# Reassignment of early first-block attention units between VectorE and TensorE for the probability transposes, with the matching slot-reuse waits

A Trainium2 kernel in raw Bass, reviewed for correctness before it was run.

## The reference

~~~python
import jax, jax.numpy as jnp
from jax import lax
import numpy as np
D_MODEL = 1024
BATCH = 1
SEQ = 512
DEPTH = 1
GRID_W = 64
NA_WIDTH = D_MODEL // 2
NA_HEADS = 8
NA_HEAD_DIM = NA_WIDTH // NA_HEADS
WIN_ROWS_MAX = 8
WIN_COLS = 16
POOL_WIDTH = D_MODEL - NA_WIDTH
POOL_WINDOWS = (2, 4, 8, 16)
POOL_GROUPS = len(POOL_WINDOWS)
POOL_GROUP_DIM = POOL_WIDTH // POOL_GROUPS
MIX_WIDTH = NA_WIDTH + POOL_WIDTH
IN_WIDTH = 3 * NA_WIDTH + POOL_WIDTH
D_FF = -(-8 * D_MODEL // (3 * 256)) * 256
EPS = 1e-6
def rms_norm(x, g):
    xf = x.astype(jnp.float32)
    y = xf * lax.rsqrt(jnp.mean(xf * xf, axis=-1, keepdims=True) + EPS)
    return (y * g.astype(jnp.float32)).astype(x.dtype)
def neighbourhood_attention(q, k, v, rpb):
    B, T, H, Dh = q.shape
    rows = T // GRID_W
    wr = min(WIN_ROWS_MAX, rows)
    q = q.reshape(B, rows, GRID_W, H, Dh)
    k = k.reshape(B, rows, GRID_W, H, Dh)
    v = v.reshape(B, rows, GRID_W, H, Dh)
    row_start = jnp.clip(jnp.arange(rows) - wr // 2, 0, rows - wr)
    cols = jnp.arange(GRID_W)
    col_idx = jnp.clip(cols - WIN_COLS // 2, 0, GRID_W - WIN_COLS)[:, None] + jnp.arange(WIN_COLS)
    col_rel = col_idx - cols[:, None] + (WIN_COLS - 1)
    rpb_cols = rpb.astype(jnp.float32)[:, :, col_rel]
    scale = Dh ** -0.5
    def one_row(r):
        rs = row_start[r]
        kb = lax.dynamic_slice_in_dim(k, rs, wr, axis=1)
        vb = lax.dynamic_slice_in_dim(v, rs, wr, axis=1)
        kg = kb[:, :, col_idx]
        vg = vb[:, :, col_idx]
        qr = lax.dynamic_index_in_dim(q, r, axis=1, keepdims=False)
        row_rel = rs + jnp.arange(wr) - r + (WIN_ROWS_MAX - 1)
        bias = jnp.transpose(rpb_cols[:, row_rel], (0, 2, 1, 3))
        s = jnp.einsum('bqhd,bwqkhd->bhqwk', qr, kg,
                       preferred_element_type=jnp.float32) * scale + bias[None]
        p = jax.nn.softmax(s.reshape(B, H, GRID_W, wr * WIN_COLS), axis=-1)
        p = p.reshape(B, H, GRID_W, wr, WIN_COLS).astype(v.dtype)
        return jnp.einsum('bhqwk,bwqkhd->bqhd', p, vg)
    out = lax.map(one_row, jnp.arange(rows))
    return jnp.moveaxis(out, 0, 1).reshape(B, T, H * Dh)
def multiscale_pool(u, w_pool, pool_scale):
    B, T, C = u.shape
    uf = u.astype(jnp.float32)
    csum = jnp.concatenate([jnp.zeros((B, 1, C), jnp.float32), jnp.cumsum(uf, axis=1)], axis=1)
    t = jnp.arange(T)
    outs = []
    for g, w in enumerate(POOL_WINDOWS):
        sl = slice(g * POOL_GROUP_DIM, (g + 1) * POOL_GROUP_DIM)
        lo = jnp.clip(t - w // 2, 0, T)
        hi = jnp.clip(t + w // 2, 0, T)
        cg = csum[:, :, sl]
        mean = (cg[:, hi] - cg[:, lo]) / (hi - lo).astype(jnp.float32)[:, None]
        outs.append(mean - uf[:, :, sl])
    d = jnp.stack(outs, axis=2).astype(u.dtype)
    y = jnp.einsum('btgc,gcd->btgd', d, w_pool).reshape(B, T, C)
    return y * pool_scale
def first_inputs(seed: int = 0) -> dict:
    key = jax.random.key(seed)
    ks = jax.random.split(key, 14)
    f32 = jnp.float32
    nrm = lambda k, shape, fan_in: jax.random.normal(k, shape, f32) * fan_in ** -0.5
    gain = lambda k, shape: 1.0 + 0.02 * jax.random.normal(k, shape, f32)
    return {
        "x": jax.random.normal(ks[0], (BATCH, SEQ, D_MODEL), f32),
        "norm1_g": gain(ks[1], (DEPTH, D_MODEL)),
        "w_in": nrm(ks[2], (DEPTH, D_MODEL, IN_WIDTH), D_MODEL),
        "q_norm_g": gain(ks[3], (DEPTH, NA_HEAD_DIM)),
        "k_norm_g": gain(ks[4], (DEPTH, NA_HEAD_DIM)),
        "rpb": 0.1 * jax.random.normal(ks[5], (DEPTH, NA_HEADS, 2 * WIN_ROWS_MAX - 1, 2 * WIN_COLS - 1), f32),
        "w_pool": nrm(ks[6], (DEPTH, POOL_GROUPS, POOL_GROUP_DIM, POOL_GROUP_DIM), POOL_GROUP_DIM),
        "pool_scale": gain(ks[7], (DEPTH, POOL_WIDTH)),
        "w_out": nrm(ks[8], (DEPTH, MIX_WIDTH, D_MODEL), MIX_WIDTH),
        "norm2_g": gain(ks[9], (DEPTH, D_MODEL)),
        "w_gate": nrm(ks[10], (DEPTH, D_MODEL, D_FF), D_MODEL),
        "w_up": nrm(ks[11], (DEPTH, D_MODEL, D_FF), D_MODEL),
        "w_down": nrm(ks[12], (DEPTH, D_FF, D_MODEL), D_FF),
    }
def first_block(x, norm1_g, w_in, q_norm_g, k_norm_g, rpb, w_pool, pool_scale, w_out,
              norm2_g, w_gate, w_up, w_down):
    B, T, _ = x.shape
    for l in range(DEPTH):
        h = rms_norm(x, norm1_g[l])
        proj = h @ w_in[l]
        q = proj[..., :NA_WIDTH].reshape(B, T, NA_HEADS, NA_HEAD_DIM)
        k = proj[..., NA_WIDTH:2 * NA_WIDTH].reshape(B, T, NA_HEADS, NA_HEAD_DIM)
        v = proj[..., 2 * NA_WIDTH:3 * NA_WIDTH].reshape(B, T, NA_HEADS, NA_HEAD_DIM)
        u = proj[..., 3 * NA_WIDTH:]
        q = rms_norm(q, q_norm_g[l])
        k = rms_norm(k, k_norm_g[l])
        a = neighbourhood_attention(q, k, v, rpb[l])
        p = multiscale_pool(u, w_pool[l], pool_scale[l])
        x = x + jnp.concatenate([a, p], axis=-1) @ w_out[l]
        h2 = rms_norm(x, norm2_g[l])
        x = x + (jax.nn.silu(h2 @ w_gate[l]) * (h2 @ w_up[l])) @ w_down[l]
    return x
HEAD_DIM = 64
N_HEADS = 8
N_KV_HEADS = 2
GROUP = N_HEADS // N_KV_HEADS
WINDOW = 128
BLOCK = 128
ATTN_SCALE = HEAD_DIM ** -0.5
ATTN_WIDTH = N_HEADS * HEAD_DIM
KV_WIDTH = N_KV_HEADS * HEAD_DIM
CONV_GROUPS = 8
CONV_WIDTH = CONV_GROUPS * 64
CONV_K = 3
IN_WIDTH_2 = ATTN_WIDTH + 2 * KV_WIDTH + 3 * CONV_WIDTH + 2 * D_MODEL
D_FF_2 = 2816
FFN_CONV_K = 3
NORM_EPS = 1e-5
def rms_norm_2(x, g):
    xf = x.astype(jnp.float32)
    y = xf * lax.rsqrt(jnp.mean(xf * xf, axis=-1, keepdims=True) + NORM_EPS)
    return (y * g.astype(jnp.float32)).astype(x.dtype)
def causal_depthwise_conv(x, w):
    k_width, ch = w.shape
    return lax.conv_general_dilated(
        x, w[:, None, :].astype(x.dtype), window_strides=(1,), padding=((k_width - 1, 0),),
        dimension_numbers=("NWC", "WIO", "NWC"), feature_group_count=ch)
def sliding_window_attention(q, k, v, sinks):
    b, s, _ = q.shape
    nb = s // BLOCK
    q = q.reshape(b, nb, BLOCK, N_KV_HEADS, GROUP, HEAD_DIM)
    k = k.reshape(b, nb, BLOCK, N_KV_HEADS, HEAD_DIM)
    v = v.reshape(b, nb, BLOCK, N_KV_HEADS, HEAD_DIM)
    def with_prev(t):
        prev = jnp.pad(t, ((0, 0), (1, 0), (0, 0), (0, 0), (0, 0)))[:, :-1]
        return jnp.concatenate([prev, t], axis=2)
    kw, vw = with_prev(k), with_prev(v)
    scores = jnp.einsum("bnqhgd,bnkhd->bnhgqk", q, kw).astype(jnp.float32) * ATTN_SCALE
    qi = jnp.arange(BLOCK)[:, None]
    kj = jnp.arange(2 * BLOCK)[None, :]
    dist = qi + BLOCK - kj
    band = (dist >= 0) & (dist < WINDOW)
    real = (jnp.arange(nb)[:, None, None] > 0) | (kj[None] >= BLOCK)
    mask = band[None] & real
    scores = jnp.where(mask[None, :, None, None], scores, -jnp.inf)
    sink = jnp.broadcast_to(sinks.astype(jnp.float32).reshape(1, 1, N_KV_HEADS, GROUP, 1, 1),
                            scores.shape[:-1] + (1,))
    probs = jax.nn.softmax(jnp.concatenate([scores, sink], axis=-1), axis=-1)[..., :-1]
    out = jnp.einsum("bnhgqk,bnkhd->bnqhgd", probs.astype(v.dtype), vw)
    return out.reshape(b, s, ATTN_WIDTH)
def second_inputs(seed: int = 0) -> dict:
    key = jax.random.key(seed)
    ks = jax.random.split(key, 16)
    f32 = jnp.float32
    def nrm(k, shape, scale):
        return jax.random.normal(k, shape, f32) * scale
    return {
        "x": nrm(ks[0], (BATCH, SEQ, D_MODEL), 1.0),
        "mix_norm": 1.0 + nrm(ks[1], (DEPTH, D_MODEL), 0.02),
        "w_in": nrm(ks[2], (DEPTH, D_MODEL, IN_WIDTH_2), D_MODEL ** -0.5),
        "b_in": nrm(ks[3], (DEPTH, IN_WIDTH_2), 0.02),
        "sinks": nrm(ks[4], (DEPTH, N_HEADS), 0.5),
        "conv_w": nrm(ks[5], (DEPTH, CONV_K, CONV_WIDTH), CONV_K ** -0.5),
        "w_attn_branch": nrm(ks[6], (DEPTH, ATTN_WIDTH, D_MODEL), ATTN_WIDTH ** -0.5),
        "w_conv_branch": nrm(ks[7], (DEPTH, CONV_WIDTH, D_MODEL), CONV_WIDTH ** -0.5),
        "w_out": nrm(ks[8], (DEPTH, D_MODEL, D_MODEL), D_MODEL ** -0.5),
        "ffn_norm": 1.0 + nrm(ks[9], (DEPTH, D_MODEL), 0.02),
        "w_up": nrm(ks[10], (DEPTH, D_MODEL, 2 * D_FF_2), D_MODEL ** -0.5),
        "ffn_conv_w": nrm(ks[11], (DEPTH, FFN_CONV_K, 2 * D_FF_2), FFN_CONV_K ** -0.5),
        "w_down": nrm(ks[12], (DEPTH, D_FF_2, D_MODEL), D_FF_2 ** -0.5),
        "final_norm": 1.0 + nrm(ks[13], (D_MODEL,), 0.02),
    }
def second_block(x, mix_norm, w_in, b_in, sinks, conv_w, w_attn_branch, w_conv_branch, w_out,
              ffn_norm, w_up, ffn_conv_w, w_down, final_norm):
    h = x
    splits = np.cumsum([ATTN_WIDTH, KV_WIDTH, KV_WIDTH, CONV_WIDTH, CONV_WIDTH, CONV_WIDTH, D_MODEL])
    for l in range(DEPTH):
        xn = rms_norm_2(h, mix_norm[l])
        proj = jnp.einsum("bsd,dp->bsp", xn, w_in[l]) + b_in[l]
        q, k, v, cb, cc, cx, ga, gc = jnp.split(proj, splits, axis=-1)
        attn = sliding_window_attention(q, k, v, sinks[l])
        conv = cb * causal_depthwise_conv(cc * cx, conv_w[l])
        merged = (jax.nn.sigmoid(ga) * jnp.einsum("bsc,cd->bsd", attn, w_attn_branch[l])
                  + jax.nn.sigmoid(gc) * jnp.einsum("bsc,cd->bsd", conv, w_conv_branch[l]))
        h = h + jnp.einsum("bsd,de->bse", merged, w_out[l])
        hn = rms_norm_2(h, ffn_norm[l])
        up = causal_depthwise_conv(jnp.einsum("bsd,df->bsf", hn, w_up[l]), ffn_conv_w[l])
        gate, val = jnp.split(up, 2, axis=-1)
        h = h + jnp.einsum("bsf,fd->bsd", jax.nn.silu(gate) * val, w_down[l])
    return rms_norm_2(h, final_norm)
def setup_inputs(seed=0):
    out = dict(first_inputs(seed))
    for name, value in second_inputs(seed + 1).items():
        if name != "x":
            out[name + "_2"] = value
    return out
def reference(
    x, norm1_g, w_in, q_norm_g, k_norm_g, rpb, w_pool, pool_scale, w_out, norm2_g, w_gate, w_up,
    w_down, mix_norm_2, w_in_2, b_in_2, sinks_2, conv_w_2, w_attn_branch_2, w_conv_branch_2,
    w_out_2, ffn_norm_2, w_up_2, ffn_conv_w_2, w_down_2, final_norm_2,
):
    x = first_block(
        x, norm1_g, w_in, q_norm_g, k_norm_g, rpb, w_pool, pool_scale, w_out, norm2_g, w_gate,
        w_up, w_down,
    )
    return second_block(
        x, mix_norm_2, w_in_2, b_in_2, sinks_2, conv_w_2, w_attn_branch_2, w_conv_branch_2,
        w_out_2, ffn_norm_2, w_up_2, ffn_conv_w_2, w_down_2, final_norm_2,
    )
_drawn_inputs = setup_inputs
def setup_inputs(seed=0):
    import zlib
    import numpy as np
    out = dict(_drawn_inputs(seed))
    spreads = {}
    factors = {'norm1_g': 3.579,
     'q_norm_g': 8.0,
     'k_norm_g': 8.0,
     'rpb': 5.164,
     'pool_scale': 4.05,
     'norm2_g': 3.542,
     'mix_norm_2': 3.828,
     'b_in_2': 3.375,
     'sinks_2': 64.0,
     'ffn_norm_2': 23.24,
     'final_norm_2': 7.721}
    for name, (base, spread) in spreads.items():
        noise = np.random.default_rng([zlib.crc32(name.encode()), seed]).standard_normal(out[name].shape)
        drawn = base * np.exp(spread * noise) if base else spread * noise
        out[name] = __import__('jax').numpy.asarray(drawn.astype(out[name].dtype))
    for name, factor in factors.items():
        out[name] = (out[name] * factor).astype(out[name].dtype)
    return out
~~~

## The kernel before

This version passed the check below.

Parts that the change does not touch are left out, as marked.

~~~python
from contextlib import ExitStack
import concourse.bass as bass
from concourse import mybir
ALU = mybir.AluOpType
ACT = mybir.ActivationFunctionType
F32 = mybir.dt.float32
F32R = mybir.dt.float32r
AX_X = mybir.AxisListType.X
P = 128
MASKED = -1e30
def two_blocks(
    nc, x, norm1_g, w_in, q_norm_g, k_norm_g, rpb, w_pool, pool_scale, w_out, norm2_g, w_gate, w_up,
    w_down, mix_norm_2, w_in_2, b_in_2, sinks_2, conv_w_2, w_attn_branch_2, w_conv_branch_2,
    w_out_2, ffn_norm_2, w_up_2, ffn_conv_w_2, w_down_2, final_norm_2, out,
):
    T, D = x.shape[1], x.shape[2]
    KC = D // P
    NT = T // P
    F = w_gate.shape[2]
    FC = F // P
    assert (T, D, F, w_up_2.shape[2]) == (512, 1024, 2816, 2 * F)
    HALF = KC * P
    GROUPS = [(g, min(KC, FC - g)) for g in range(0, FC, KC)]
    HEADS, HD = 8, 64
    GRID = 64
    ROWS = T // GRID
    RB, CB = rpb.shape[2], rpb.shape[3]
    UNITS = 16
    QUARTERS = 4
    QC = KC // QUARTERS
# ... lines 31 to 33 left out
    FFN_PANELS = FC + len(GROUPS) * D // 256
# ... lines 35 to 38 left out
    PANELS = FFN2 + FFN_PANELS
    with ExitStack() as ctx:
        def sb(name, shape, dt=F32):
            return ctx.enter_context(nc.sbuf_tensor(name, shape, dt))
        def sem(name):
            return ctx.enter_context(nc.semaphore(name))
        ps = ctx.enter_context(nc.psum_tensor("ps", [P, 8, 512], F32))
# ... lines 46 to 55 left out
        sq_sum = sb("sq_sum", [P, T])
        sq = sb("sq", [P, 2, T])
        ident = sb("ident", [P, P])
        ones = sb("ones", [P, P])
# ... lines 60 to 84 left out
        V_ROWS = [0, 0, 0]
# ... lines 86 to 96 left out
        Q_ROW = V_ROWS[0]
        V_ROWS[0] += 2
        taps = ffn_conv_w_2[0].rearrange("t (r c) -> t r c", c=P)
        FR = 2 * FC
# ... lines 101 to 103 left out
        NV = sum(V_ROWS)
# ... lines 105 to 111 left out
        bias = mid[:, 6144:10240]
        p1 = mid[:, 10240:11264].rearrange("p (b s) -> p b s", b=2)
        pt1 = mid[:, 11264:12288].rearrange("p (b s) -> p b s", b=2)
        PAD = 8
        U = T + 2 * PAD
# ... lines 117 to 120 left out
        BR = 256
        BIAS_ROWS = [(c, 0, (ROWS - 1) * CB + 24) if c < 8 else (c, 8, (ROWS - 1) * CB + 23) for c in range(16)]
# ... lines 123 to 136 left out
        CZ = T + 4
# ... lines 138 to 199 left out
        inv_ready = sem("inv_ready")
        probs_ready = sem("probs_ready")
        probs_turned = sem("probs_turned")
        pt_ready = sem("pt_ready")
        pv_done = sem("pv_done")
        heads_hi = sem("heads_hi")
        heads_ready = sem("heads_ready")
# ... lines 207 to 243 left out
        WARM_FIRST, WARM_NEXT = 6, 4
        def first_cols(q, m):
            return slice(m * HALF + q * QC * P, m * HALF + (q + 1) * QC * P)
        def low_of(t):
            return t.bitcast(F32)
        def bank(n, m):
            return ps[:, (2 * (n % 2) if n >= 0 else 6) + m, :]
        def static(n):
            return isinstance(n, int)
        def ffn_plan(base):
            plan, n = [], base
            for f0, nf in GROUPS:
                plan.append((n, n + nf, f0, nf))
                n += nf + D // 256
            return plan
        def squares_before(r):
            return NT + KC * (r - 1) if r else 0
        SPAN = UNITS + 3
        def beside(first, count, units):
            steps = [(n, m, k) for n in range(first, first + count) for m in range(2)
                     for k in range(0, KC, 2)]
            cut = [len(steps) * u // units for u in range(units + 1)]
            return [steps[a:b] for a, b in zip(cut, cut[1:])] + [[] for _ in range(SPAN - units)]
        IN1_ORDER = (0, 2, 4, 1, 3, 5, 6, 7)
        QK = [("qk"[c % 2], c // 2) for c in range(8)]
        HALF_QK = len(QK) // 2
        def qk_panel(c):
            return (0, 1, 3, 4)[2 * (c // 4) + c % 2]
        def qk_block(c):
            return c // 2 % 2
        def qk_chunk(c):
            name, i = QK[c]
            return (q1 if name == "q" else k1)[:, i, :]
        def qk_bank(c):
            return ps[:, 4 + c if c < HALF_QK else 4 + c % 2, :]
        steps1 = [s for steps in beside(IN1 + 3, 5, 1) for s in steps][KC // 2:]
        BESIDE1 = []
        for count in (4, 4, 4, 3, 3, 3, 3, 2, 2, 2, 2, 2, 2, 0, 0, 0, 0, 0, 0):
            BESIDE1.append(steps1[:count])
            steps1 = steps1[count:]
        assert not steps1
        def v_bank(a):
            return ps[:, 6 + a, :] if a < 2 else bank(5, a - 2)
        Q_TAKE_AT, K_TAKE_AT, SUMS_QK_AT, ROOTS_AT, INVERT_AT = 1, 3, 4, 5, 5
        SPREAD_AT, NORM_AT = {6: (4, 5), 8: (6, 7)}, {7: (4, 5), 9: (6, 7)}
        V_TURN_AT, V_TAKE_AT = {0: (0, 1), 7: (2, 3)}, 6
        V_COPY_AT = {1: (0, 1), 8: (2, 3)}
        SUMS_AT = {8: (0, (0,)), 9: (1, (0, 1)), 11: (2, (0,)), 12: (2, (1, 2)),
                   13: (3, (0,)), 14: (3, (1, 2)), 15: (3, (3,))}
        MEANS_AT, POOL_AT = {9: 0, 10: 1, 13: 2, 16: 3}, {10: 0, 11: 1, 14: 2, 17: 3}
        OUT1_AT = {13: 0, 14: 4, 15: 1, 16: 5, 17: 2, 18: 6}
        AFTER = 2
        BESIDE2 = beside(IN2 + 4, 5, SPAN) + [[] for _ in range(AFTER)]
        IN2_ORDER = (0, 1, 2, 3, 5, 7, 6, 8, 4)
        CONV_PART = {IN2 + 3: (0, 0), IN2 + 4: (1, 0), IN2 + 5: (2, 0),
                     IN2 + 6: (1, 1), IN2 + 7: (2, 1), IN2 + 8: (0, 1)}
        def ends(part):
            return [u for u, steps in enumerate(BESIDE2) for n, m, k in steps
                    if CONV_PART[n][0] == part and k == KC - 2]
        CX_END, CB_END = ends(2), [0, 0] + ends(0)
        CONV_AT = [(x + 1, x + 2, max(x + 3, y + 1), max(x + 3, y + 1) + 1) for x, y in zip(CX_END, CB_END)]
        def probs(p, u):
            return p[:, u % 4, :] if u % 4 < 2 else sq[:, u % 4 - 2, :]
        DVE_TURNS = (2, 4)
        def by_pe(u):
            return u - u % 2 not in DVE_TURNS
        def pe_turns(u):
            return sum(by_pe(v) for v in range(u))
        def unit1(u):
            return 2 * (u // 4) + u % 2, ((3, 0), (1, 2))[u // 2 % 2]
        def keys1(b):
            return (b - 1, b) if b else (0, 3)
        def unit2(u):
            return 2 * (u // 4) + u % 2, ((0, 1), (2, 3))[u // 2 % 2]
        assert (PANELS - 1) % 2 == 0
        LAST = PANELS - D // 256
        def y_bank(t, half):
            return ps[:, 4 * (1 - half) + t, :]
        def y_half(half):
            return slice(512 * half, 512 * half + 512)
        Y_PARTS = ((0, slice(0, 512)), (1, slice(0, 256)), (1, slice(256, 512)))
        def inner(ap):
            return ap.rearrange("p (w x) -> p w x", x=GRID)[:, :, 8:56].rearrange("p w (b c) -> p b w c", c=16)
        def border(ap):
            return ap.rearrange("p (w e c) -> p w e c", e=8, c=8)[:, :, 0:8:7, :]
        def rows_up(ap, dim):
            dims = [list(d) for d in ap.ap]
            offset = ap.offset + (ROWS - 1) * dims[dim][0]
            dims[dim][0] = -dims[dim][0]
            return bass.AP(ap.tensor, offset, dims)
        def inner_q(ap):
            return rows_up(ap[:, P:T].rearrange("p (b c w) -> p b w c", b=3, c=16), 2)
        def border_q(ap):
            return rows_up(ap[:, 0:P].rearrange("p (e c w) -> p w e c", e=2, c=8), 1)
        def by_chunk(ap):
            return ap.rearrange("p (w j c) -> p j w c", j=4, c=16)
        def twice(ap):
            return bass.AP(ap.tensor, ap.offset, [list(ap.ap[0]), [0, 2], list(ap.ap[-1])])
        block = ctx.enter_context(nc.Block())
        @block.sync
        def _(sp):
            def load_x(q):
                c = slice(q * QC * P, (q + 1) * QC * P)
                sp.dma_start(x_in[:, :, c], x[0, :, c].rearrange("(t p) c -> p t c", p=P)).then_inc(x_landed[q], 16)
            def load(n, s, srcs, chunks=KC):
                for m, src in enumerate(srcs):
                    if not static(n) or n >= 2:
                        sp.wait_ge(w_lo_ready, 2 * n + m - 3)
                    sp.dma_start(
                        w_stage[:, s, m * HALF:(m + 1) * HALF].rearrange("p (k c) -> p k c", c=P)[:, 0:chunks, :],
                        src.rearrange("(k p) c -> p k c", p=P)).then_inc(w_landed[s][m], 16)
            def cols(w, c):
                return w[:, bass.ds(c, P)]
            def load_pairs(n0, panels, w, c0):
                with sp.Fori(0, panels // 2) as i:
                    for j in range(2):
                        c = c0 + i * 512 + j * 256
                        load(n0 + 2 * i + j, (n0 + j) % 2, [cols(w, c), cols(w, c + P)],
                             w.shape[0] // P)
            def load_ffn(base, w_g, w_u, up0, w_d):
                for n0, nd, f0, nf in ffn_plan(base):
                    with sp.Fori(0, nf // 2) as i:
                        for j in range(2):
                            c = i * 256 + (f0 + j) * P
                            load(n0 + 2 * i + j, (n0 + j) % 2, [cols(w_g, c), cols(w_u, c + up0)])
                    load_pairs(nd, D // 256, w_d[f0 * P:(f0 + nf) * P, :], 0)
            def load_first(q, signals):
                for m in range(2):
# ... lines 372 to 423 left out
        def _(pool):
# ... lines 425 to 459 left out
            low_part(2, 0)
            pool.wait_ge(bias_landed, 16 * len(BIAS_ROWS))
            pool.wait_ge(sq_added, NT)
            for h in range(HEADS // 2):
# ... lines 464 to 490 left out
        def _(act):
# ... lines 492 to 496 left out
            def high_part(n, s, m, read=None):
                act.wait_ge(w_landed[s][m], 8 * n - 8 * s + 16)
                if read is not None:
                    act.wait_ge(mm_done, 2 * read + m + 1)
                elif not static(n) or n >= 2:
                    act.wait_ge(mm_done, 2 * n + m - 3)
                c = slice(m * HALF, (m + 1) * HALF)
                act.activation(w_hi[:, s, c], w_stage[:, s, c], ACT.Copy).then_inc(w_hi_ready, 1)
            def ahead(n, s, blocks=(0, 1)):
                if not static(n) or n + 2 < PANELS:
                    for m in blocks:
                        high_part(n + 2, s, m)
            def norm_chunk(r, m, par, gain):
                act.activation(chunk(h_hi, m), chunk(xT, m), ACT.Copy, scale=col(gain, m)).then_inc(x_scaled, 1)
                if r or m >= 2:
                    wait_apart(sq_added, squares_before(r) + m - 1)
                act.activation(sq[:, par, :], chunk(xT, m), ACT.Square).then_inc(x_squared, 1)
            def norm_root(r):
                act.wait_ge(norm_summed, r + 1)
# ... lines 516 to 565 left out
            def exps(u, p):
                act.wait_ge(scores_read, u + 1)
                for i in range(2):
                    q = probs(p, u)[:, i * 256:(i + 1) * 256]
                    act.activation(q, q, ACT.Exp, scale=-1.0, bias=neg_max[:, u % 2, i:i + 1],
                                   accum_out=exp_sum[:, u % 2, i:i + 1]).then_inc(exp_done, 1)
            def copy_pt(u, pt):
                act.wait_ge(probs_turned, pe_turns(u + 1))
                if u >= 2:
                    act.wait_ge(pv_done, u - 1)
                act.activation(pt[:, u % 2, :], ps[:, 6, :], ACT.Copy).then_inc(pt_ready, 1)
            for u in range(SPAN):
                if u == UNITS - 1:
                    copy_pt(u - 2, pt1)
                if u < UNITS:
                    exps(u, p1)
                if u == Q_TAKE_AT:
                    for c in (4, 6):
# ... lines 584 to 587 left out
                if u == ROOTS_AT:
                    qk_roots(1)
                if 2 <= u < UNITS + 2 and u != UNITS - 1 and by_pe(u - 2):
                    copy_pt(u - 2, pt1)
                if u == ROOTS_AT + 1:
                    root_high(1)
                if u >= 6 and u % 4 == 2:
                    a = (u - 6) // 4
                    act.wait_ge(pv_done, 4 * a + 4)
                    act.activation(inner(chunk(g_hi, a)), inner_q(ps[:, 7, :]), ACT.Copy)
                    act.activation(border(chunk(g_hi, a)), border_q(ps[:, 7, :]), ACT.Copy).then_inc(heads_hi, 1)
# ... lines 599 to 617 left out
            def ffn(base, r, second):
                done = FC if second else 0
                for gi, (n0, nd, f0, nf) in enumerate(ffn_plan(base)):
                    if gi == 0:
                        norm_root(r)
                    with act.Fori(0, nf // 2) as i:
                        for j in range(2):
# ... lines 625 to 640 left out
                            act.activation(chunk(g_hi, 2 * i + j), up, ACT.Copy).then_inc(f_hi, 1)
                    if gi < len(GROUPS) - 1:
                        with act.Fori(0, 2) as i:
                            for j in range(2):
                                ahead(nd + 2 * i + j, (nd + j) % 2)
                    elif not second:
                        update_norm(nd, 2, "mix")
            update_norm(OUT1, 1, "norm2")
# ... lines 649 to 659 left out
            for u in range(SPAN + AFTER):
# ... lines 661 to 667 left out
                if u >= 6 and u % 4 == 2:
                    a = (u - 6) // 4
                    act.wait_ge(pv_done, UNITS + 4 * a + 4)
                    act.activation(chunk(g_hi, a), ps[:, 7, :], ACT.Copy).then_inc(heads_hi, 1)
                for c, at in enumerate(CONV_AT):
# ... lines 673 to 685 left out
            def gate_pair(m, behind=2, n=None):
                for e in range(2):
                    if n is not None:
                        ahead(n, (MIX2 + 1) % 2, [e])
                    wait_apart(evacuated, 2 * MIX2 + 4 * m + behind + 1 + e)
# ... lines 691 to 739 left out
        def _(dve):
# ... lines 741 to 743 left out
            def add_squares(r, m, squares):
                dve.wait_ge(x_squared, squares_before(r) + m + 1)
                if not static(m) or m:
                    dve.wait_ge(sq_added, squares_before(r) + m)
                dve.wait_ge(sum_cleared, r)
# ... lines 749 to 754 left out
            def norm_low(r, m, par, gain):
                x_low(r, m, gain)
                add_squares(r, m, sq[:, par, :])
            def norm_factor(r):
                dve.wait_ge(norm_rooted, r + 1)
# ... lines 760 to 782 left out
            def x_take(m):
                dve.wait_ge(x_turned, m + 1)
                dve.tensor_copy(chunk(xT, m), ps[:, m % 4, :]).then_inc(x_ready, 1)
            def x_low_of_bank(m):
                dve.wait_ge(x_scaled, m + 1)
                dve.scalar_tensor_tensor(chunk(h_lo, m), ps[:, m % 4, :], col("norm1", m),
                                         low_of(chunk(h_hi, m)), ALU.mult, ALU.subtract)\
                   .then_inc(h_ready, 1)
            for q in range(QUARTERS):
                for m in range(QC * q, QC * q + QC):
                    x_take(m)
                for m in range(QC * q, QC * q + QC):
                    x_low_of_bank(m)
            for t in range(NT):
                dve.wait_ge(x_squared, t + 1)
                dve.tensor_scalar(sq_sum[:, t * P:(t + 1) * P], ident[:, :], x_sq[:, t:t + 1], None,
                                  ALU.mult).then_inc(sq_added, 1)
            norm_factor(0)
            def q_take(c):
                n, m = qk_panel(c), qk_block(c)
                dve.wait_ge(mm_done, 2 * n + m + 1)
                b = bank(n or -1, m)
                dve.tensor_tensor(inner_q(qk_chunk(c)), inner(b), inner(rs[:, :]), ALU.mult)
                dve.tensor_tensor(border_q(qk_chunk(c)), border(b), border(rs[:, :]),
                                  ALU.mult).then_inc(evacuated, 1)
            def k_take(c):
                take_in(qk_panel(c), qk_block(c), qk_panel(c), qk_chunk(c))
            def qk_invert(half):
                dve.wait_ge(qk_rooted, half + 1)
                dve.reciprocal(qk_root[:, :], qk_root[:, :]).then_inc(qk_inverted, 1)
            def root_low(half):
                dve.wait_ge(qk_high, half + 1)
                dve.tensor_tensor(qk_parts[1], qk_root[:, :], low_of(qk_parts[0]), ALU.subtract).then_inc(qk_low, 1)
            def qk_norm(c):
                dve.wait_ge(qk_spread, c + 1)
                dve.scalar_tensor_tensor(qk_chunk(c), qk_chunk(c), col(QK[c][0]), qk_bank(c),
                                         ALU.mult, ALU.mult).then_inc(qk_ready, 1)
            def v_take(n, m):
                if n == 5:
                    dve.wait_ge(v_turned, m + 1)
                dve.wait_ge(mm_done, 2 * n + m + 1)
                dve.tensor_tensor(v_t[:, m, 0:T].rearrange("p (j w c) -> p j w c", j=4, c=16),
                                  by_chunk(bank(n, m)), by_chunk(rs[:, :]), ALU.mult).then_inc(evacuated, 1)
            def v_copy(a):
                dve.wait_ge(v_turned, a + 1)
                dve.tensor_copy(v1[:, :, a * P:(a + 1) * P],
                                v_bank(a).rearrange("p (j c) -> p j c", j=4)).then_inc(v_ready, 1)
            def normalise(u, p):
                i = u % 2
                dve.wait_ge(exp_done, 2 * u + 2)
                total = exp_sum[:, i, :]
                if u >= UNITS:
                    dve.wait_ge(sink_done, u - UNITS + 1)
                    dve.tensor_tensor(exp_all[:, i, :], total, exp_sink[:, i, :], ALU.add).then_inc(sum_ready, 1)
                    dve.wait_ge(sum_ready, u - UNITS + 1)
                    total = exp_all[:, i, :]
                dve.reciprocal(inv_sum[:, i, :], total).then_inc(inv_ready, 1)
                dve.wait_ge(inv_ready, u + 1)
                for b in range(2):
                    q = probs(p, u)[:, b * 256:(b + 1) * 256]
                    ins = dve.tensor_scalar(q, q, inv_sum[:, i, b:b + 1], None, ALU.mult)
                ins.then_inc(probs_ready, 1)
            def turn_pair(u, p, pt):
                dve.wait_ge(probs_ready, u + 2)
                dve.wait_ge(pv_done, u)
                both = p[:, 0:2, :] if u % 4 == 0 else sq[:, :, :]
                for i in range(4):
                    for j in range(4):
                        rows, cols = (t.rearrange("p b (n c) -> p (b n) c", c=P) for t in
                                      (both[32 * i:32 * i + 32, :, :], pt[32 * j:32 * j + 32, :, :]))
                        ins = dve.transpose(cols[:, :, 32 * i:32 * i + 32], rows[:, :, 32 * j:32 * j + 32])
                ins.then_inc(pt_ready, 2)
            def negated_scores(u, p, tables, factor, bound):
                for i, table in enumerate(tables):
                    c = slice(i * 256, (i + 1) * 256)
                    ins = dve.tensor_tensor_reduce(
                        out=probs(p, u)[:, c], in0=ps[:, 4 + u % 2, c], in1=table, scale=-factor,
                        scalar=bound, op0=ALU.add, op1=ALU.min, accum_out=neg_max[:, u % 2, i:i + 1])
                ins.then_inc(scores_read, 1)
            for c in (0, 2):
                q_take(c)
            for c in (1, 3):
                k_take(c)
            v_take(2, 0)
            dve.wait_ge(vec_turned, 1)
            dve.tensor_copy(vec[:, KC:NV], ps[:, 5, KC:NV]).then_inc(vec_ready, 1)
            dve.wait_ge(vec_ready, 1)
            qk_invert(0)
            root_low(0)
            v_take(2, 1)
            for c in range(HALF_QK):
                qk_norm(c)
            dve.wait_ge(bias_ready, HEADS)
            def pool_sums(g, doublings):
                m = g % 2
                body = u_pad[:, m, PAD:PAD + T]
                if 0 in doublings:
                    n = IN1 + 6 + g // 2
                    if g >= 2:
                        dve.wait_ge(pool_mm, g - 1)
                    take_in(n, m, n, body)
                    dve.wait_ge(evacuated, 2 * n + m + 1)
                for k in doublings:
                    d = 1 << k
                    src, n_in = (win[:, (k - 1) % 2, :], U - d + 1) if k else (u_pad[:, m, :], U)
                    if k:
                        dve.wait_ge(win_step, steps_before(g) + k)
                    dve.tensor_tensor(win[:, k % 2, 0:n_in - d], src[:, 0:n_in - d], src[:, d:n_in],
                                      ALU.add).then_inc(win_step, 1)
            def pool_means(g):
                m = g % 2
                body = u_pad[:, m, PAD:PAD + T]
                w = 1 << g
                sums = win[:, m, PAD - w:PAD - w + T]
                def ends(ap):
                    return ap.rearrange("p (b x) -> p b x", x=8)[:, 0:64:63, :]
                dve.wait_ge(win_step, steps_before(g) + g + 1)
                dve.tensor_tensor(edge[:, m, :, :], ends(sums), inv_edge[:, g, :, :], ALU.mult).then_inc(win_step, 1)
                dve.wait_ge(win_step, steps_before(g) + g + 2)
                dve.tensor_tensor(ends(body), edge[:, m, :, :], ends(body), ALU.subtract).then_inc(win_step, 1)
                mid_part = slice(8, T - 8)
                dve.scalar_tensor_tensor(body[:, mid_part], sums[:, mid_part], 0.5 / w, body[:, mid_part],
                                         ALU.mult, ALU.subtract).then_inc(pool_in, 1)
            def steps_before(g):
                return sum(3 + i for i in range(g))
            for u in range(SPAN + 1):
                if u < UNITS:
                    h, bs = unit1(u)
                    dve.wait_ge(scores_done, u + 1)
                    if u >= 4:
                        dve.wait_ge(probs_turned, pe_turns(u - 3))
                    at = [bias[:, (2 * h + s) * 256:(2 * h + s + 1) * 256] for s in range(2)]
                    negated_scores(u, p1, [at[b == 0] for b in bs], 1.0, -4 * MASKED)
                for a in V_COPY_AT.get(u, ()):
                    v_copy(a)
                if u == min(SUMS_AT):
                    dve.memset(u_pad[:, :, 0:PAD], 0.0)
                    dve.memset(u_pad[:, :, PAD + T:U], 0.0).then_inc(pads_cleared, 1)
                    dve.wait_ge(pads_cleared, 1)
                    dve.wait_ge(edge_ready, 1)
                if u >= 7 and u % 4 == 3:
                    a = (u - 7) // 4
                    dve.wait_ge(heads_hi, a + 1)
                    dve.tensor_tensor(inner(chunk(g_lo, a)), inner_q(ps[:, 7, :]),
                                      inner(low_of(chunk(g_hi, a))), ALU.subtract)
                    dve.tensor_tensor(border(chunk(g_lo, a)), border_q(ps[:, 7, :]),
                                      border(low_of(chunk(g_hi, a))), ALU.subtract).then_inc(heads_ready, 1)
                if 1 <= u <= UNITS:
                    normalise(u - 1, p1)
                if u - 2 in DVE_TURNS:
                    turn_pair(u - 2, p1, pt1)
                if u == INVERT_AT:
                    qk_invert(1)
                for c in NORM_AT.get(u, ()):
                    qk_norm(c)
                if u == Q_TAKE_AT:
                    for c in (4, 6):
                        q_take(c)
                if u == K_TAKE_AT:
                    for c in (5, 7):
                        k_take(c)
                if u == V_TAKE_AT:
                    dve.memset(sq_sum[:, :], 0.0).then_inc(sum_cleared, 1)
                    for m in range(2):
                        v_take(5, m)
                    root_low(1)
                if u in MEANS_AT:
                    pool_means(MEANS_AT[u])
                if u in SUMS_AT:
                    pool_sums(*SUMS_AT[u])
                if u - 1 in POOL_AT:
                    g = POOL_AT[u - 1]
                    dve.wait_ge(pool_hi, g + 1)
                    dve.scalar_tensor_tensor(chunk(g_lo, 4 + g), ps[:, g, :], col("pool", g),
                                             low_of(chunk(g_hi, 4 + g)), ALU.mult, ALU.subtract)\
                       .then_inc(pool_ready, 1)
            dve.tensor_scalar(neg_sink[:, :], sink[:, :], -1.0, None, ALU.mult).then_inc(sink_ready, 1)
            dve.wait_ge(sink_ready, 1)
            def update(n, e, par, m):
                dve.wait_ge(mm_done, 2 * n + e + 1)
                dve.tensor_tensor(chunk(xT, m), chunk(xT, m), bank(par, e), ALU.add).then_inc(evacuated, 1)
            def update_norm(n0, r, gain):
                with dve.Fori(0, 2) as i:
                    for j in range(2):
                        n = n0 + 2 * i + j
                        for e in range(2):
                            update(n, e, n0 + j, 4 * i + 2 * j + e)
                        for e in range(2):
                            dve.wait_ge(evacuated, 2 * n + e + 1)
                            norm_low(r, 4 * i + 2 * j + e, e, gain)
                dve.wait_ge(sum_high, r)
                dve.tensor_tensor(sum_parts[1], sq_sum[:, :], low_of(sum_parts[0]), ALU.subtract).then_inc(sum_low, 1)
            def ffn(base, r, second):
                done = FC if second else 0
                norm_factor(r)
                for gi, (n0, nd, f0, nf) in enumerate(ffn_plan(base)):
                    with dve.Fori(0, nf // 2) as i:
                        for j in range(2):
                            n = n0 + 2 * i + j
                            f = done + f0 + j + 2 * i
                            off = 2 if second else 0
                            for e in range(2):
                                take_in(n, e, n0 + j, f_in[:, 2 * e + j, off:off + T])
                            if second:
                                c = f0 + j + 2 * i
                                for tap in range(2):
                                    for e in range(2):
                                        o = f_cv[:, 2 * e + j, :]
                                        if tap:
                                            dve.wait_ge(f_tap_vec, 4 * (f - FC) + e + 1)
                                        else:
                                            dve.wait_ge(evacuated, 2 * n + e + 1)
                                            dve.wait_ge(f_tap_act, 2 * (f - FC) + e + 1)
                                        dve.scalar_tensor_tensor(
                                            o, f_in[:, 2 * e + j, 1 - tap:1 - tap + T],
                                            col(f"fconv{1 - tap}", c + FC * e), o, ALU.mult, ALU.add)\
                                           .then_inc(f_tap_vec, 1)
                                dve.wait_ge(f_tap_vec, 4 * (f - FC) + 4)
                            else:
                                dve.wait_ge(evacuated, 2 * n + 2)
                            t = f_cv if second else f_in
                            gate, up = t[:, j, 0:T], t[:, 2 + j, 0:T]
                            dve.wait_ge(f_silu, f + 1)
                            dve.tensor_tensor(up, gate, up, ALU.mult).then_inc(f_prod, 1)
                            dve.wait_ge(f_hi, f + 1)
                            dve.tensor_tensor(chunk(g_lo, 2 * i + j), up, low_of(chunk(g_hi, 2 * i + j)),
                                              ALU.subtract).then_inc(f_ready, 1)
                    if gi < len(GROUPS) - 1:
                        with dve.Fori(0, 2) as i:
                            for j in range(2):
                                for e in range(2):
                                    update(nd + 2 * i + j, e, nd + j, 4 * i + 2 * j + e)
                    elif not second:
                        update_norm(nd, 2, "mix")
            update_norm(OUT1, 1, "norm2")
# ... lines 1018 to 1138 left out
        def _(pe):
# ... lines 1140 to 1149 left out
            def open_block(n, m):
                pe.wait_ge(w_lo_ready, 2 * n + m + 1)
                if not static(n) or n >= 2:
                    pe.wait_ge(evacuated, 2 * n + m - 3)
            def of(hi, lo):
                return lambda m, k: (hi[:, k * T:(k + 1) * T], lo[:, k * T:(k + 1) * T])
            H, G = of(h_hi, h_lo), of(g_hi, g_lo)
            def panel(n, par, operands, ready=None, base=0, order=range(KC)):
                order = list(order)
                for blocks in ([(0, 1)] if ready is not None else [(0,), (1,)]):
                    for m in blocks:
                        open_block(n, m)
                    for a, k in enumerate(order):
                        if ready is not None:
                            pe.wait_ge(ready, base + k + 1)
                        step(par % 2, blocks, k, operands, a == 0, a == len(order) - 1)
            def busy(count):
                for _ in range(count):
# ... lines 1168 to 1255 left out
            block(2, 0)
            pe.wait_ge(vec_landed, 16 * (len(vec_loads) + 4))
            at = 0
            for tile, rows in enumerate(V_ROWS):
# ... lines 1260 to 1267 left out
            def turn_probs(u, p):
                if not by_pe(u):
                    return
                pe.wait_ge(probs_ready, u + 1)
                if u:
                    pe.wait_ge(pt_ready, u)
                for j in range(4):
                    ins = pe.transpose(ps[:, 6, j * P:(j + 1) * P], probs(p, u)[:, j * P:(j + 1) * P], ident[:, :])
                ins.then_inc(probs_turned, 1)
            def score_pair(u, unit, queries, keys):
                for i in range(2):
                    for e in range(2):
# ... lines 1280 to 1284 left out
                        if i == 1:
                            ins.then_inc(scores_done, 1)
            def value_pair(u, unit, pt, value, keys):
                pe.wait_ge(pt_ready, u + 2)
                if u % 4 == 0 and u:
                    pe.wait_ge(heads_ready, u // 4)
                bs = unit(u % UNITS)[1]
                for i, b in enumerate(bs):
                    seen = [(s, j) for s, j in enumerate(keys(b)) if j >= 0]
                    for s, j in seen:
                        for e in range(2):
                            h = unit((u + e) % UNITS)[0]
                            ins = pe.matmul(ps[HD * e:HD * e + HD, 7, b * P:(b + 1) * P], value(h, j),
                                            pt[:, e, (2 * i + s) * P:(2 * i + s + 1) * P],
                                            start=(s, j) == seen[0], stop=(s, j) == seen[-1])
                            if (i, s) == (1, seen[-1][0]):
                                ins.then_inc(pv_done, 1)
            def beside_unit(steps):
                for n, m, k in steps:
# ... lines 1304 to 1332 left out
            for u in range(0, SPAN + 1, 2):
# ... lines 1334 to 1343 left out
                if u >= 4:
                    pe.wait_ge(v_ready, 2 if u - 4 < UNITS // 2 else 4)
                    value_pair(u - 4, unit1, pt1, lambda h, j: v1[:, j, h * HD:(h + 1) * HD], keys1)
                if 4 <= u < UNITS + 2:
                    turn_probs(u - 2, p1)
                beside_unit(BESIDE1[u] if u < SPAN else [])
                for a in V_TURN_AT.get(u, ()):
# ... lines 1351 to 1355 left out
                if u == 2:
                    pe.wait_ge(v_ready, 2)
                    turn_probs(0, p1)
                pool_matmul(u)
                if 4 <= u < UNITS + 2:
                    turn_probs(u - 1, p1)
                if u in SPREAD_AT:
                    pe.wait_ge(scores_read, u + 2)
# ... lines 1364 to 1369 left out
                if u == 2:
                    turn_probs(1, p1)
                if u + 1 < SPAN:
                    pool_matmul(u + 1)
# ... lines 1374 to 1458 left out
            NF = GROUPS[-1][1]
            F_DONE = FC + GROUPS[-1][0]
# ... lines 1461 to 1479 left out
_INS = ["x", "norm1_g", "w_in", "q_norm_g", "k_norm_g", "rpb", "w_pool", "pool_scale", "w_out", "norm2_g",
# ... lines 1481 to 1483 left out
def kernel(**inputs):
# ... lines 1485 to 1489 left out
    for name in _INS:
        a = np.ascontiguousarray(inputs[name])
        arrays["in_" + name] = a
        args.append(nc.dram_tensor("in_" + name, a.shape, mybir.dt.from_np(a.dtype), kind="ExternalInput").ap())
    shape = inputs["x"].shape
    args.append(nc.dram_tensor("out_0", shape, F32, kind="ExternalOutput").ap())
# ... lines 1496 to 1499 left out
~~~

## The change

In the first block's attention, a few probability tiles are transposed on VectorE in 32×32 blocks instead of going through TensorE, PSUM bank 6 and a ScalarE copy. The change moves that set from units 2 to 5 to units 1, 2 and 3. Unit 1 is turned alone at trip 3 and units 2 and 3 together at trip 5, so units 4 and 5 return to the TensorE path. `turn_pair` becomes `turn_units`, which handles one or two units, and the score writer gains a wait on `pt_ready` before it refills a slot that VectorE turned.

~~~diff
--- before.py
+++ after.py
@@ -303,11 +303,11 @@
         CX_END, CB_END = ends(2), [0, 0] + ends(0)
         CONV_AT = [(x + 1, x + 2, max(x + 3, y + 1), max(x + 3, y + 1) + 1) for x, y in zip(CX_END, CB_END)]
         def probs(p, u):
             return p[:, u % 4, :] if u % 4 < 2 else sq[:, u % 4 - 2, :]
-        DVE_TURNS = (2, 4)
+        DVE_TURNS = {3: (1,), 5: (2, 3)}
         def by_pe(u):
-            return u - u % 2 not in DVE_TURNS
+            return all(u not in units for units in DVE_TURNS.values())
         def pe_turns(u):
             return sum(by_pe(v) for v in range(u))
         def unit1(u):
             return 2 * (u // 4) + u % 2, ((3, 0), (1, 2))[u // 2 % 2]
@@ -841,18 +841,20 @@
                 for b in range(2):
                     q = probs(p, u)[:, b * 256:(b + 1) * 256]
                     ins = dve.tensor_scalar(q, q, inv_sum[:, i, b:b + 1], None, ALU.mult)
                 ins.then_inc(probs_ready, 1)
-            def turn_pair(u, p, pt):
-                dve.wait_ge(probs_ready, u + 2)
-                dve.wait_ge(pv_done, u)
-                both = p[:, 0:2, :] if u % 4 == 0 else sq[:, :, :]
+            def turn_units(units, p, pt):
+                u, n = units[0], len(units)
+                dve.wait_ge(probs_ready, u + n)
+                if u >= 2:
+                    dve.wait_ge(pv_done, u)
+                source = p[:, u % 2:u % 2 + n, :] if u % 4 < 2 else sq[:, u % 2:u % 2 + n, :]
                 for i in range(4):
                     for j in range(4):
                         rows, cols = (t.rearrange("p b (n c) -> p (b n) c", c=P) for t in
-                                      (both[32 * i:32 * i + 32, :, :], pt[32 * j:32 * j + 32, :, :]))
+                                      (source[32 * i:32 * i + 32, :, :], pt[32 * j:32 * j + 32, u % 2:u % 2 + n, :]))
                         ins = dve.transpose(cols[:, :, 32 * i:32 * i + 32], rows[:, :, 32 * j:32 * j + 32])
-                ins.then_inc(pt_ready, 2)
+                ins.then_inc(pt_ready, n)
             def negated_scores(u, p, tables, factor, bound):
                 for i, table in enumerate(tables):
                     c = slice(i * 256, (i + 1) * 256)
                     ins = dve.tensor_tensor_reduce(
@@ -910,8 +912,10 @@
                     h, bs = unit1(u)
                     dve.wait_ge(scores_done, u + 1)
                     if u >= 4:
                         dve.wait_ge(probs_turned, pe_turns(u - 3))
+                        if not by_pe(u - 4):
+                            dve.wait_ge(pt_ready, u - 3)
                     at = [bias[:, (2 * h + s) * 256:(2 * h + s + 1) * 256] for s in range(2)]
                     negated_scores(u, p1, [at[b == 0] for b in bs], 1.0, -4 * MASKED)
                 for a in V_COPY_AT.get(u, ()):
                     v_copy(a)
@@ -928,10 +932,10 @@
                     dve.tensor_tensor(border(chunk(g_lo, a)), border_q(ps[:, 7, :]),
                                       border(low_of(chunk(g_hi, a))), ALU.subtract).then_inc(heads_ready, 1)
                 if 1 <= u <= UNITS:
                     normalise(u - 1, p1)
-                if u - 2 in DVE_TURNS:
-                    turn_pair(u - 2, p1, pt1)
+                if u == 5:
+                    turn_units(DVE_TURNS[u], p1, pt1)
                 if u == INVERT_AT:
                     qk_invert(1)
                 for c in NORM_AT.get(u, ()):
                     qk_norm(c)
@@ -940,8 +944,10 @@
                         q_take(c)
                 if u == K_TAKE_AT:
                     for c in (5, 7):
                         k_take(c)
+                if u == 3:
+                    turn_units(DVE_TURNS[u], p1, pt1)
                 if u == V_TAKE_AT:
                     dve.memset(sq_sum[:, :], 0.0).then_inc(sum_cleared, 1)
                     for m in range(2):
                         v_take(5, m)
~~~

## The check

The check is the build for the chip, then a run in the instruction-level simulator with its race detector on. The run must end, and the outputs must be finite and agree with the reference within bounds. The ways it can end:

A. it passes
B. a data race: two accesses to the same memory (SBUF, PSUM or DRAM) that nothing orders, a PSUM bank conflict among them
C. a semaphore race: a wait that different increments can meet, or an increment or clear that is not ordered with a wait and can change what the wait sees
D. deadlock or hang: instructions wait on each other for ever, whether the build finds the cycle, the simulator stops, or the run times out
E. NaN or inf turns up in an output or on the way
F. wrong values: finite, but they differ from the reference by more than the check allows
G. a read of memory that was never written or still holds another tile's data, or an access out of bounds
H. the build refuses the kernel: no space, an operand or instruction that the hardware rules do not allow, or a check of the builder such as low-precision accumulation
I. the chip stops the program with an error

## The review, before the run

**`pt_ready`, the riskiest place.** ScalarE (`copy_pt`) and VectorE (`turn_units`) both increment it. The sequence is now ScalarE unit 0 (+1), VectorE unit 1 (+1), VectorE units 2 and 3 (+2), then ScalarE from unit 4 on.

The first two are not ordered with each other. `copy_pt(0)` follows `exps(2)` on ScalarE, while VectorE at trip 3 has only seen `exp_done` 6. Only a wait for 1 would be ambiguous. The one such wait was in `turn_probs(1)`, which now returns at `if not by_pe(u)`.

The remaining early waits are these:
- `value_pair(0)` waits for 2, and VectorE at u=5 waits for 2. Both need both increments.
- VectorE at u=6 waits for 3 and at u=7 for 4. Both are met by the +2.
- `value_pair(2)` and `turn_probs(4)` wait for 4.

The +2 cannot come early, because it sits behind `dve.wait_ge(pv_done, u)` with u=2, hence behind `value_pair(0)`. ScalarE's `copy_pt(4)` needs `pv_done` 3, hence `value_pair(2)`. Every wait therefore has one possible set of increments.

**`probs_turned`.** `pe_turns` gives 1 after unit 0, still 1 through unit 3, and 2 after unit 4.
- `copy_pt(0)` waits for 1, `copy_pt(4)` for 2 and `copy_pt(5)` for 3.
- The score waits at u=4..7 are all 1, and u=8 waits for 2.
- PE increments once for each unit it turns, so the counts agree.

**Probability slots.** Unit 1 lies in `p1[:, 1]`. It is normalised at trip 2, read at trip 3 after `probs_ready` 2, and overwritten by unit 5 after `pt_ready` 2. Units 2 and 3 lie in `sq`. They are read at trip 5 after `probs_ready` 4, and overwritten at trips 6 and 7 after 3 and 4.

**`pt1`.** Unit 0 (ScalarE, slot 0) and unit 1 (VectorE, slot 1) touch disjoint columns. Units 2 and 3 overwrite both slots after `pv_done` 2. `copy_pt(4)` waits for 3, which the last e=0 matmul of `value_pair(2)` supplies. For unit 1, `if u >= 2` rightly skips the wait. Any earlier use of that region by the Pool engine's bias work is behind `bias_ready`.

**PSUM bank 6.** Unit 0 is copied before `pt_ready` can reach 2. `turn_probs(4)` waits for 4 and `turn_probs(5)` for 5, the latter reachable only through `copy_pt(4)`. The least trusted place is here: units 4 and 5 bring bank 6 back into use at PE trip 6. The bank of the second-half q/k sums (`SUMS_QK_AT` 4, read at `ROOTS_AT` 5) is not shown. If it were bank 6, no line shown would order `turn_probs(4)` after the root's read. The second-half spread uses banks 4 and 5 behind `scores_read`, which suggests the sums do too.

**Deadlock.**
- VectorE trip 3 waits on nothing new from outside, since `normalise(1)` was issued at trip 2.
- Trip 5 needs `value_pair(0)`, which needs `v_ready` 2, `copy_pt(0)` and unit 1. All three come earlier.
- PE trip 6 needs the +2 from VectorE trip 5, which needs nothing from PE trip 6.
- `turn_probs(5)` needs `normalise(5)` and `copy_pt(4)`. Neither depends on the spread or on later PE work.
- ScalarE's `root_high(1)` follows `copy_pt(4)`, and `root_low(1)` follows `normalise(5)`, so no cycle closes.

**Shapes.** Unit 1 uses `p[:, 1:2, :]` and `pt[..., 1:2, :]`. Merging `(b n)` has steps 512 and 128 with four chunks, so it is regular. The transposes become [32, 4, 32] instead of [32, 8, 32]. Row block i and column block j still swap correctly, and the 16 instructions cover the whole tile. The increment on the last one covers the earlier ones in queue order.

**Numerics and initialisation.** Transposes only move values. All of `pt1` is written before each read.

**Second block.** Its units start at 16 and all belong to PE. The visible counts go through `pe_turns`.

Chances: A 70%, B 13%, C 7%, D 4%, E 1%, F 2%, G 1%, H 2%, I 0%.

Forecast: A.

## The result

The version passed the check. It also gave the right result on a Trainium2 chip.

## An earlier try

An earlier version of this change failed with a data race:

~~~text
RaceCondition: Single-core race (core 0)
WRITE(sq) without proper synchronization with prior op READ(sq) which is DVE instruction #125, but this WRITE is only synchronized with DVE instructions through #122.
Prior Instruction I-3280 : DVE StreamTranspose wait:S[pv_done]>=2 out=[dt.float32@mid_set+11264:[[14400, 32], [128, 8], [1, 32]]] in=[dt.float32@sq_set:[[1024, 32], [128, 8], [1, 32]]] 
Current Instruction I-3300 : DVE TENSOR_TENSOR_REDUCE_ADD_MIN wait:S[probs_turned]>=1 out=[dt.float32@sq_set:[[1024, 128], [1, 256]], dt.float32@neg_max_set:[[4, 128], [1, 1]]] in=[dt.float32@ps_set+2048:[[4096, 128], [1, 256]], dt.float32@mid_set+7168:[[14400, 128], [1, 256]], 4000000000000000000000000000000, -1] isa_opcode=174 verify=True op_name=TENSOR_TENSOR_REDUCE_ADD_MIN rd1_en=True subdim=0 shape=CustomDveShape.TTSS imm2=0.0 row=1 perf_max=0 stateful=False 
~~~

From that version to this one:

~~~diff
--- before.py
+++ after.py
@@ -907,18 +907,20 @@
                                          ALU.mult, ALU.subtract).then_inc(pool_in, 1)
             def steps_before(g):
                 return sum(3 + i for i in range(g))
             for u in range(SPAN + 1):
                 if u < UNITS:
                     h, bs = unit1(u)
                     dve.wait_ge(scores_done, u + 1)
                     if u >= 4:
                         dve.wait_ge(probs_turned, pe_turns(u - 3))
+                        if not by_pe(u - 4):
+                            dve.wait_ge(pt_ready, u - 3)
                     at = [bias[:, (2 * h + s) * 256:(2 * h + s + 1) * 256] for s in range(2)]
                     negated_scores(u, p1, [at[b == 0] for b in bs], 1.0, -4 * MASKED)
                 for a in V_COPY_AT.get(u, ()):
                     v_copy(a)
                 if u == min(SUMS_AT):
                     dve.memset(u_pad[:, :, 0:PAD], 0.0)
                     dve.memset(u_pad[:, :, PAD + T:U], 0.0).then_inc(pads_cleared, 1)
                     dve.wait_ge(pads_cleared, 1)
                     dve.wait_ge(edge_ready, 1)
~~~

## Which parts matter

Each of these was run through the same check:

- the change without its part at lines 914 to 914 (from `at = [bias[:, (2 * h + s) * 256:(2 * h + s + 1) * 256] for s in range(`) of the kernel before: failed with a data race ("RaceCondition: Single-core race (core 0) / WRITE(sq) without proper synchronization with prior op READ(sq) which is DVE instruction #125, but this WRITE is only synchronized with DVE instructions through #122. / Prior Instruction I-3280 : DVE StreamTranspose wait:S[pv_done]>=2 out=[dt.float32@mid_set+11264:[[14400, 32], [128, 8], [1, 32]]] in=[dt.float32@sq_set:[[1024, 32], [128, 8], [1, 32]]] ")

## Why

**Refilling a slot that VectorE turned.** This is the place the runs decide. Units 2 and 3 lie in `sq` and are read by the sixteen `dve.transpose` instructions at trip 5. Unit 6 writes the first of those slots at trip 6. The old wait, `dve.wait_ge(probs_turned, pe_turns(u - 3))`, says nothing about VectorE: `pe_turns(3)` is 1, met by TensorE's turn of unit 0. The line that orders the two is `dve.wait_ge(pt_ready, u - 3)`, here for 3. Only the +2 on the last transpose can carry the count from 2 past it.

The earlier try lacked that wait and failed with a race on `sq`. The run with the part left out reports the same read with the same instruction numbers, though its message is cut off before the write, so the two count as one piece of evidence.

The report can be placed by counting:
- The reader waits for `pv_done` 2 and moves 8 blocks. It is the first transpose of the two-unit turn.
- The writer waits for `probs_turned` 1 and reads `ps_set+2048`, which is bank 4, so u is even. It fills the start of `sq`, so u % 4 is 2. The bias at 7168 gives 2h + s = 4, so h is 2. That is unit 6.

The two instruction numbers fit as well. In trip 5, `normalise(4)` waits on its own reciprocal through `inv_ready`. Two `tensor_scalar` instructions follow, and then the first transpose. That is three steps, as from #122 to #125, so the last thing the writer knew to be finished was that reciprocal.

This also explains why the old schedule held without the wait. It turned units 2 and 3 at trip 4. `normalise(4)` at trip 5 then waited on a reciprocal issued after the transposes, before trip 6 wrote the slot. Moving the turn to trip 5 lost that accidental fence. By the same reading, trips 5 and 7 still have a `normalise` between turn and overwrite, so the new wait seems needed only at trip 6. No run tested the three separately.

**Counts of `pt_ready`.** No line shown orders ScalarE's copy of unit 0 and VectorE's turn of unit 1, so a wait for 1 could be met by either. None remains in the code shown: `turn_probs(1)` returns at `if not by_pe(u)`. `value_pair(0)` and the score wait at trip 5 ask for 2 and need both. `ins.then_inc(pt_ready, n)` keeps the total equal to the units turned. A fixed 2 would put the count one ahead after unit 1, and later waits would pass early (not run).

**The guarded wait.** `if u >= 2:` before `dve.wait_ge(pv_done, u)` matters for unit 1. Without it, VectorE at trip 3 would wait for `pv_done` 1 before its transposes. That increment comes from `value_pair(0)` at TensorE's trip 4, which first waits for `pt_ready` 2. ScalarE can supply only one of the two, because its next copy, unit 4, needs `probs_turned` 2 from TensorE's trip 6. VectorE and TensorE would wait on each other for ever (not run).

**`pt1` and shapes.** Unit 0 fills slot 0 and unit 1 fills slot 1. Units 2 and 3 overwrite both only after `pv_done` 2. `copy_pt(4)` waits for 3. The slice `u % 2:u % 2 + n` puts unit 1 in its own slot. A slice fixed at `0:n` would put unit 1 where unit 0's copy goes (not run).

**What is not settled.** Whether bank 6 is shared with the second-half q/k sums depends on lines left out. The pass shows no conflict, but not which line prevents one. Whether the earlier try would give wrong numbers on the chip is also open. The Trainium skill's "VectorE: DVE Perf Modes" measures stale same-engine reads after writes, whereas this was a write after a read.

## On a chip

This version also gave the right result on a Trainium2 chip, so the pass is confirmed for that run. A right result does not by itself prove that every order is enforced; that rests on the race detector and the waits in the code. Nothing shown tells whether the racing earlier version would have gone wrong on the chip.

## The review in hindsight

The forecast was right, and the deciding step was the slot trace: "They are read at trip 5 after `probs_ready` 4, and overwritten at trips 6 and 7 after 3 and 4." The 3 at trip 6 is the wait whose absence made the earlier try race. The review also saw that the +2 cannot come early, and that the one ambiguous wait for 1 had gone with `turn_probs(1)`.

One gap is real but small. The review lists the three new waits as equals and never asks what would order each refill without them. Walking VectorE's own waits answers that. After the turns at trips 3 and 5, `normalise` at trips 4 and 6 waits on `inv_ready` before the writes at trips 5 and 7. Between the turn at trip 5 and the write at trip 6 there is no such wait. That places the weight on one wait, and shows why the old schedule needed none.

The doubt about bank 6 was stated as depending on lines that are left out. The pass did not bear it out.

## What to carry to other kernels

When work moves from one engine to another, or to a later trip, list again what frees each buffer slot: a wait on the old engine's semaphore may now pass without covering the new reader. Two accesses to the same memory by two VectorE instructions, at least one of them a write, also need an order that the race detector can see, and a fence that came by chance from an unrelated wait can vanish when an instruction moves by one trip. Where two engines increment one semaphore, look for any wait whose value either of them could meet.
